# A change to a kernel

A Trainium2 kernel in raw Bass. Each change is traced through the code before it is run; then its result is given, and at the end why.

## The inputs

From the reference program:

~~~python
D_MODEL = 1024
BATCH = 1
SEQ = 512
DEPTH = 1
GRID_W = 64
CTX_LEN = 256
NA_HEADS = 8
NA_HEAD_DIM = 64
NA_WIDTH = NA_HEADS * NA_HEAD_DIM
NA_KH = 8
NA_KW = 16
NA_QB_W = 16
NA_KB_W = NA_QB_W + NA_KW
NA_NCB = GRID_W // NA_QB_W
HG_HEADS = 4
HG_DK = 128
HG_WIDTH = HG_HEADS * HG_DK
HG_CHUNK = 64
MIX_WIDTH = NA_WIDTH + HG_WIDTH
IN_COLS = 3 * NA_WIDTH + 5 * HG_WIDTH
PEER_HEADS = 8
PEER_NKEYS = 128
PEER_EXPERTS = PEER_NKEYS * PEER_NKEYS
PEER_TOPK = 16
PEER_DQ = 256
PEER_BLOCK = 128
N_MOD = 6
EPS = 1e-6
DEPTH_2 = 2
N_MEM = 256
HEAD_DIM = 64
N_MEM_HEADS = 4
MEM_WIDTH = N_MEM_HEADS * HEAD_DIM
CONV_WIDTH = D_MODEL - MEM_WIDTH
CONV_K = 3
N_Q_HEADS = CONV_WIDTH // HEAD_DIM
N_KV_HEADS = 4
GROUP = N_Q_HEADS // N_KV_HEADS
Q_WIDTH = N_Q_HEADS * HEAD_DIM
KV_WIDTH = N_KV_HEADS * HEAD_DIM
A_PROJ = 3 * CONV_WIDTH + MEM_WIDTH
B_PROJ = Q_WIDTH + MEM_WIDTH
WINDOW = 128
BLOCK = 128
REL_BUCKETS = 32
REL_MAX_DIST = 128
N_A = DEPTH_2 // 2
N_B = DEPTH_2 - N_A
def setup_inputs(seed=0):
    out = dict(first_inputs(seed))
    for name, value in second_inputs(seed + 1).items():
        if name != "x":
            out[name + "_2"] = value
    return out
def setup_inputs(seed=0):
    import zlib
    import numpy as np
    out = dict(_drawn_inputs(seed))
    spreads = {}
    factors = {'b_mod': 3.397,
     'norm1': 3.205,
     'na_rpb': 8.0,
     'hg_lb': 3.259,
     'hg_norm': 4.134,
     'kv_norm_2': 6.553,
     'b_sinks_2': 8.0,
     'mem_norm_2': 8.0}
    for name, (base, spread) in spreads.items():
        noise = np.random.default_rng([zlib.crc32(name.encode()), seed]).standard_normal(out[name].shape)
        drawn = base * np.exp(spread * noise) if base else spread * noise
        out[name] = jnp.asarray(drawn.astype(out[name].dtype))
    for name, factor in factors.items():
        out[name] = (out[name] * factor).astype(out[name].dtype)
    return out
~~~

## The kernel

This version passes the check below. Parts that the changes do not touch are left out, as marked.

~~~python
from contextlib import ExitStack
import numpy as np
import concourse.bass as bass
from concourse import mybir
from concourse.alu_op_type import AluOpType as ALU
ACT = mybir.ActivationFunctionType
AX = mybir.AxisListType
F32 = mybir.dt.float32
F32R = mybir.dt.float32r
U32 = mybir.dt.uint32
ds = bass.ds
P = 128
D, T, L, MEM = 1024, 512, 256, 256
KC = D // P
TT, LT = T // P, L // P
# ... lines 16 to 19 left out
HG_H, DK = 4, 128
CH = 128
NCH = T // CH
LEVELS = 7
# ... lines 24 to 42 left out
class Chain:
    def __init__(self, engine, sem):
        self.engine, self.sem, self.done, self.turn = engine, sem, 0, 0
# ... lines 46 to 49 left out
    def loop(self, i, per):
        self.before, self.per, self.turn, self.done = self.done, per, i * per + self.done, 0
    def end(self, turns):
        assert self.done == self.per, (self.done, self.per)
        self.done, self.turn = self.before + turns * self.per, 0
def program(nc, io, out):
    whole = ExitStack()
    def sb(name, shape, dt=F32, on=whole):
        return on.enter_context(nc.sbuf_tensor(name, shape, dt))
    def sem(name):
        return whole.enter_context(nc.semaphore(name))
    ps = whole.enter_context(nc.psum_tensor("ps", [P, 8, 512], F32))
# ... lines 62 to 64 left out
    hT = sb("hT", [P, KC, T])
# ... lines 66 to 74 left out
    wslot = wring[:, :].rearrange("p (s k n) -> p s k n", s=6, k=KC)
    SLOTS = 6
    w_landed = [sem(f"w_landed{u}") for u in range(SLOTS)]
    mm_done = [sem(f"mm_done{u}") for u in range(SLOTS)]
    evacuated = [sem(f"evacuated{u}") for u in range(SLOTS)]
    landed, turns, left = [0] * SLOTS, [1] * SLOTS, [1] * SLOTS
# ... lines 81 to 83 left out
        for dst, src in pieces:
            sp.dma_start(dst, src).then_inc(w_landed[u], 16)
    def weights_in(pe, u, it, pieces=1):
        pe.wait_ge(w_landed[u], 16 * (landed[u] + pieces * (it + 1)))
    def project(pe, u, it, bank, rhs, pieces=1):
# ... lines 89 to 101 left out
    hi_ready = [sem(f"hi_ready{u}") for u in range(SPLIT)]
    split_done = [sem(f"split_done{u}") for u in range(SPLIT)]
    rhs_hi_ready, rhs_ready = sem("rhs_hi_ready"), sem("rhs_ready")
# ... lines 105 to 109 left out
    def load_split(sp, u, t, *pieces):
        sp.wait_ge(split_done[u], splits[u] + t)
        sp.nop(nofuse=True)
        for dst, src in pieces:
            sp.dma_start(dst, src).then_inc(w_landed[u], 16)
    def split_hi(act, parts, u, t, pieces=1):
        weights_in(act, u, t, pieces)
        act.wait_ge(mm_done[u], turns[u] + t)
        act.activation(parts[0][:, u, :, :], wslot[:, u, :, :], ACT.Copy).then_inc(hi_ready[u], 1)
    def split_lo(dve, parts, u, t):
        dve.wait_ge(hi_ready[u], his[u] + t + 1)
        dve.tensor_tensor(parts[1][:, u, :, :], wslot[:, u, :, :], parts[0][:, u, :, :].bitcast(F32), ALU.subtract).then_inc(split_done[u], 1)
    def rhs_hi(act, parts, src):
        for k in range(KC):
            act.activation(parts[2][:, k, :], src[:, k, :], ACT.Copy).then_inc(rhs_hi_ready, 1)
    def rhs_lo(dve, parts, src):
        for k in range(KC):
            dve.wait_ge(rhs_hi_ready, rhs_chunks[0] + k + 1)
            dve.tensor_tensor(parts[3][:, k, :], src[:, k, :], parts[2][:, k, :].bitcast(F32), ALU.subtract).then_inc(rhs_ready, 1)
    def product(pe, parts, u, t, bank, hi, lo, n=KC, chunk_in=None):
# ... lines 130 to 137 left out
        mm.then_inc(mm_done[u], 1)
# ... lines 139 to 146 left out
    norm_squared, norm_summed, norm_meaned, norm_rooted, norm_scaled, norm_chain = [sem(f"norm_{s}") for s in ("squared", "summed", "meaned", "rooted", "scaled", "chain")]
    norms = dict(parts=0, scaled=0)
    def rms_block(name, parts, eps):
        base, scaled_before = norms["parts"], norms["scaled"]
        with ExitStack() as local:
            sq = sb(f"{name}_sq", [P, KC, T], on=local)
            with nc.Block() as block:
                @block.scalar
                def _(act):
                    done = scaled_before
                    for n, (src, N, outs) in enumerate(parts, base):
                        if n > base:
                            act.wait_ge(norm_summed, n)
                        for h in range(2):
                            act.activation(sq[:, 4 * h:4 * h + 4, 0:N], src[:, 4 * h:4 * h + 4, :], ACT.Square).then_inc(norm_squared, 1)
# ... lines 162 to 180 left out
                def _(dve):
                    link = Chain(dve, norm_chain)
                    link.done = base
                    for n, (src, N, outs) in enumerate(parts, base):
# ... lines 185 to 188 left out
                        for dst, gain, shift in outs:
                            for k in range(KC):
                                dve.scalar_tensor_tensor(dst[:, k, :], src[:, k, :], gain(k), rstd[:, 0:N], ALU.mult, ALU.mult).then_inc(norm_scaled, 1)
        norms["parts"] += len(parts)
        norms["scaled"] += KC * sum(len(outs) for _, _, outs in parts)
    att_scored, att_logit_ready, att_exp_ready, att_prob_ready, att_turned, att_pT_ready, att_weighted = [
        sem(f"att_{x}") for x in ("scored", "logit_ready", "exp_ready", "prob_ready", "turned", "pT_ready", "weighted")]
    att_units = [1]
    class Attention:
# ... lines 198 to 206 left out
        def end(self, turns):
            att_units[0] += self.n * turns
# ... lines 209 to 274 left out
    def att_act(act, a, i, after=lambda v: None):
        for u in range(a.n + a.lag):
# ... lines 277 to 283 left out
            if u >= a.lag:
# ... lines 285 to 288 left out
                act.activation(a.pT[:, v % 2, 0:n], turn_bank(a, v)[:, 0:n],
                               ACT.Copy).then_inc(att_pT_ready, 1)
# ... lines 291 to 301 left out
    lb = sb("lb", [P, 2, 2, HG_H])
    ctx_mem = ExitStack()
    with ctx_mem:
        ctxT = sb("ctxT", [P, KC, L], on=ctx_mem)
        na_stack = ctx_mem.enter_context(ExitStack())
        na_bias = sb("na_bias", [P, NA_H, 16, GRID_W], on=na_stack)
        with ExitStack() as local:
# ... lines 309 to 320 left out
            consts_in, rows_in, rpb_in = sem("consts_in"), sem("rows_in"), sem("rpb_in")
            tok_in = [sem(f"tok_in{n}") for n in range(TT + 2 * LT)]
            rows_turned, silu_ready = sem("rows_turned"), sem("silu_ready")
            x_turned, x_ready = sem("x_turned"), sem("x_ready")
            rpb_turned, rpb_ready, rpb_spread, bias_ready = sem("rpb_turned"), sem("rpb_ready"), sem("rpb_spread"), sem("bias_ready")
            scr_written, bias_in = sem("scr_written"), sem("bias_in")
            na_zero, setup_v, cT_ready = sem("na_zero"), sem("setup_v"), sem("cT_ready")
# ... lines 328 to 330 left out
            with nc.Block() as block:
                @block.sync
                def _(sp):
                    for dst, name in ((ident, "ident"), (spread, "spread"), (inbucket, "inbucket"), (farmask, "farmask"), (ones, "ones")):
                        sp.dma_start(dst[:, :], io["const_" + name]).then_inc(consts_in, 16)
# ... lines 336 to 340 left out
                    for n in range(TT + 2 * LT):
                        src, r = ((io["x"], n) if n < TT else (io["ctx"], n - TT) if n < TT + LT else (io["mem"], n - TT - LT))
                        sp.dma_start(tok[:, n, :], src[r * P:(r + 1) * P, :]).then_inc(tok_in[n], 16)
# ... lines 344 to 364 left out
                def _(pe):
                    for u in range(SLOTS):
                        pe.sem_inc(mm_done[u], 1)
                        pe.sem_inc(evacuated[u], 1)
                    for u in range(SPLIT):
                        pe.sem_inc(split_done[u], 1)
                    for credit in (att_scored, att_logit_ready, att_exp_ready, att_prob_ready, att_turned, att_pT_ready, att_weighted):
                        pe.sem_inc(credit, 1)
# ... lines 373 to 392 left out
                    with pe.Fori(0, 6 * KC // 2 // MS) as i:
                        for u in range(MS):
# ... lines 395 to 399 left out
                            mm.then_inc(mm_done[u], 1)
                @block.scalar
                def _(act):
                    act.wait_ge(cT_ready, 1)
                    act.activation(cT[:, :, :], cT[:, :, :], ACT.Silu).then_inc(silu_ready, 1)
                @block.vector
                def _(dve):
# ... lines 407 to 417 left out
                    for g, (t0, k) in enumerate(groups):
                        dve.wait_ge(x_turned, g + 1)
                        dst = (xT[:, k, :] if t0 == 0 else (ctxT if t0 == TT else memT)[:, k:k + 2, :].rearrange("p k n -> p (k n)"))
                        dve.tensor_copy(dst, ps[:, g % 4, :]).then_inc(x_ready, 1)
                    for u in range(MS):
                        dve.wait_ge(mm_done[u], turns[u] + 6 * KC // 2 // MS)
# ... lines 424 to 439 left out
        with ExitStack() as local:
# ... lines 441 to 446 left out
            evac_qkv, pair_out, mask_in, na_v = sem("na_evac"), sem("na_pair_out"), sem("na_mask_in"), sem("na_chain")
# ... lines 448 to 457 left out
            with nc.Block() as block:
                @block.sync
                def _(sp):
                    sp.dma_start(colmask[:, :], io["const_colmask"]).then_inc(mask_in, 16)
                    with sp.Fori(0, PAIRS) as i:
                        for u in range(3):
                            load_weights(sp, u, i, (wslot[:, u, :, :], weights(io["w_in"], i * P + u * NA_H * DH)))
                @block.tensor
                def _(pe):
                    pe.sem_inc(evac_qkv, 5)
                    pe.sem_inc(pair_out, 1)
                    with pe.Fori(0, PAIRS) as i:
                        pe.wait_ge(att_logit_ready, a.at(i))
                        pe.wait_ge(evac_qkv, 5 * i + 5)
                        for u, (bank, rhs) in enumerate([(ps[:, 0, :], hT), (ps[:, 1, :], hT)]):
                            weights_in(pe, u, i)
                            for k in range(KC):
                                mm = pe.matmul(bank, wslot[:, u, k, :], rhs[:, k, :], start=k == 0, stop=k == KC - 1)
                            if u == 0:
                                mm.then_inc(mm_done[0], 1)
                        for k in range(KC):
                            mm = pe.matmul(ps[:, 2, 0:L], wslot[:, 1, k, :], ctxT[:, k, :], start=k == 0, stop=k == KC - 1)
                        mm.then_inc(mm_done[1], 1)
                        weights_in(pe, 2, i)
                        for t in range(TT + LT):
                            src, c = (hT, t) if t < TT else (ctxT, t - TT)
                            bank = ps[:, 3, t * P:(t + 1) * P] if t < TT else ps[:, 2, L + c * P:L + (c + 1) * P]
                            for k in range(KC):
                                mm = pe.matmul(bank, src[:, k, c * P:(c + 1) * P], wslot[:, 2, k, :], start=k == 0, stop=k == KC - 1)
                        mm.then_inc(mm_done[2], 1)
# ... lines 488 to 490 left out
                def _(act):
                    with act.Fori(0, PAIRS) as i:
                        act.wait_ge(att_weighted, a.at(i))
                        act.wait_ge(mm_done[0], turns[0] + i + 1)
                        act.activation(qT[:, :], ps[:, 0, :], ACT.Copy, scale=DH ** -0.5).then_inc(evac_qkv, 1)
                        act.wait_ge(mm_done[2], turns[2] + i + 1)
                        act.activation(kT[:, T:T + L], ps[:, 2, 0:L], ACT.Copy).then_inc(evac_qkv, 1)
                        act.activation(v[:, TT:TT + LT, :].rearrange("p t n -> p (t n)"), ps[:, 2, L:2 * L], ACT.Copy).then_inc(evac_qkv, 1)
                        att_act(act, a, i)
                        act.wait_ge(att_weighted, a.at(i) + a.n)
                        act.activation(yT[:, i, :], ps[:, 6, :], ACT.Copy).then_inc(pair_out, 1)
                @block.vector
                def _(dve):
# ... lines 504 to 506 left out
                    with dve.Fori(0, PAIRS) as i:
                        link.loop(i, att_links(a) + 1)
# ... lines 509 to 512 left out
                        dve.wait_ge(mm_done[1], turns[1] + i + 1)
                        dve.tensor_copy(kT[:, 0:T], ps[:, 1, :]).then_inc(evac_qkv, 1)
                        dve.wait_ge(mm_done[2], turns[2] + i + 1)
                        dve.tensor_copy(v[:, 0:TT, :].rearrange("p t n -> p (t n)"), ps[:, 3, :]).then_inc(evac_qkv, 1)
                        att_dve(dve, a, i, link, zeros)
                    link.end(PAIRS)
            end_ring(3, PAIRS)
            a.end(PAIRS)
        na_stack.close()
        with ExitStack() as local:
# ... lines 523 to 525 left out
            gate = sb("hg_gate", [P, T], on=local)
            v = sb("hg_v", [P, TT + LT, P], on=local)
            f = sb("hg_f", [P, 2, T + L], on=local)
            key = sb("hg_key", [P, 2, T + L], on=local)
            b = sb("hg_b", [P, 2, T + L], on=local)
            cut = sb("hg_cut", [P, LEVELS, T], on=local)
            kd = sb("hg_kd", [P, T + L], on=local)
            eb = sb("hg_eb", [P, 2, T], on=local)
            qe = sb("hg_qe", [P, 2, T], on=local)
            kdT = sb("hg_kdT", [P, TT + LT, P], on=local)
            masked = sb("hg_masked", [P, 2, LEVELS + 1, CH], on=local)
            at_ = sb("hg_at", [P, 2, NCH, CH], on=local)
# ... lines 538 to 546 stand in the diff
                                                                       sem("hg_meaned"), sem("hg_rooted"), sem("hg_head_done"))
            COL0 = 3 * NA_H * DH
            HW = HG_H * DK
            order = [list(range(NCH)), list(range(NCH))[::-1]]
            last_of = [lambda c: c * CH + CH - 1, lambda c: c * CH]
            def halves(x, n, d):
                half = CH >> (n + 1)
                y = x.rearrange("p (b e j) -> p b e j", e=2, j=half)
                lo, hi = y[:, :, 0, :], y[:, :, 1, :]
                return (hi, lo, lo[:, :, half - 1:half]) if d == 0 else (lo, hi, hi[:, :, 0:1])
            with nc.Block() as block:
                @block.sync
                def _(sp):
# ... lines 560 to 593 stand in the diff
                                pe.wait_ge(kdT_ready, 4 * i + 2)
                            for t in range(TT + LT):
                                mm = pe.transpose(ps[:, 4 + t // 4, t % 4 * P:(t % 4 + 1) * P], kd[:, t * P:(t + 1) * P], ident[:, :])
                            mm.then_inc(turned, 1)
                            pe.wait_ge(kdT_ready, 4 * i + 2 * d + 2)
                            if d:
                                pe.wait_ge(states_ready, 2 * i + 1)
                            for c in order[d][:-1]:
                                pe.matmul(ps[:, 6, c * P:(c + 1) * P], kdT[:, c, :], v[:, c, :], start=True, stop=True)
                            c = order[d][-1]
# ... lines 604 to 610 stand in the diff
                                pe.wait_ge(masked_ready, 8 * i + max(n - 1, 0) + 1)
                                for l in range(LEVELS + 1):
# ... lines 613 to 620 stand in the diff
                                mm = pe.matmul(ps[:, 7, c * CH:(c + 1) * CH], state[:, d, c, :], qe[:, d, c * CH:(c + 1) * CH], start=False, stop=d == 1)
# ... lines 622 to 656 stand in the diff
                    dve.wait_ge(lb_ready, 1)
# ... lines 658 to 670 stand in the diff
                        link(last)
                        dve.tensor_scalar(key[:, :, :], f[:, :, :], -1.0, 1.0, ALU.mult, ALU.add).then_inc(gates, 1)
                        dve.wait_ge(logs, i + 1)
                        for d in range(2):
                            go_ctx = go[:, 1, 0:1].broadcast_to([P, L])
                            flip = (lambda x: x) if d == 0 else (lambda x: x[:, ::-1])
                            dve.tensor_tensor_scan(flip(b[:, d, 0:T]), flip(go[:, d, :]), flip(f[:, d, 0:T]), 0.0, ALU.mult, ALU.add)
                            last = dve.tensor_tensor_scan(flip(b[:, d, T:T + L]), go_ctx, flip(f[:, d, T:T + L]), 0.0, ALU.mult, ALU.add)
                        link(last)
                        for d in range(2):
                            b4 = b[:, d, 0:T].rearrange("p (c j) -> p c j", j=CH)
                            end = b4[:, :, CH - 1:CH] if d == 0 else b4[:, :, 0:1]
                            ctx_end = b[:, d, T + L - 1:T + L] if d == 0 else b[:, d, T:T + 1]
                            if d:
                                dve.wait_ge(turned, 2 * i + 1)
                            dve.tensor_tensor(kd[:, 0:T].rearrange("p (c j) -> p c j", j=CH), end.broadcast_to([P, NCH, CH]), b4, ALU.subtract)
                            dve.tensor_tensor(kd[:, T:T + L], ctx_end.broadcast_to([P, L]), b[:, d, T:T + L], ALU.subtract).then_inc(args, 1)
                            if d:
                                dve.wait_ge(multiplied, 8 * i + 4)
                            for l in range(LEVELS):
                                bq, bk, mid = halves(b[:, d, 0:T], l, d)
                                oq, ok, _ = halves(cut[:, l, :], l, d)
# ... lines 693 to 695 left out
                            last.then_inc(args, 1)
                            dve.wait_ge(exps, 6 * i + 3 * d + 1)
                            dve.tensor_tensor(kd[:, :], kd[:, :], key[:, d, :], ALU.mult).then_inc(kd_ready, 1)
                            dve.wait_ge(exps, 6 * i + 3 * d + 2)
                            dve.tensor_tensor(qe[:, d, :], eb[:, d, :], q[:, :], ALU.mult)
                            dve.wait_ge(exps, 6 * i + 3 * d + 3)
                            for l in range(LEVELS):
                                oq, ok, _ = halves(cut[:, l, :], l, d)
# ... lines 704 to 707 left out
                            last.then_inc(cuts, 1)
                            dve.wait_ge(states_summed, 2 * i + d + 1)
                            c0 = order[d][0]
                            link(dve.tensor_copy(state[:, d, c0, :], ps[:, 6, order[d][-1] * P:(order[d][-1] + 1) * P]))
                            for n, c in enumerate(order[d][:-1]):
                                nxt = order[d][n + 1]
                                e = last_of[d](c)
                                ins = dve.scalar_tensor_tensor(state[:, d, nxt, :], state[:, d, c, :], eb[:, d, e:e + 1],
                                                               ps[:, 6, c * P:(c + 1) * P], ALU.mult, ALU.add)
                                if n < NCH - 2:
                                    link(ins)
                            ins.then_inc(states_ready, 1)
                            for c in range(NCH):
                                n = NCH * d + c
                                dve.wait_ge(multiplied, 8 * i + n + 1)
                                link(dve.tensor_tensor(masked[:, n % 2, :, :].rearrange("p l t -> p (l t)"), ps[:, 2 * (n % 2):2 * (n % 2) + 2, :].rearrange("p b n -> p (b n)"),
                                                       pairs[:, d, :, :].rearrange("p l t -> p (l t)"), ALU.mult))
                                dve.tensor_reduce(at_[:, d, c, :], masked[:, n % 2, :, :].rearrange("p l t -> p t l"), AX.X, ALU.add).then_inc(masked_ready, 1)
                        dve.wait_ge(summed, i + 1)
                        dve.tensor_scalar(rstd[:, :], ps[:, 6, :], 1.0 / DK, EPS1, ALU.mult, ALU.add).then_inc(meaned, 1)
                        dve.wait_ge(rooted, i + 1)
# ... lines 729 to 735 stand in the diff
        with ExitStack() as local:
            parts = split_buffers(local, name)
            with nc.Block() as block:
                @block.sync
                def _(sp):
                    with sp.Fori(0, turns_) as i:
                        for u in range(per):
                            load_split(sp, u, i, *tiles(u, i * (per * P) + u * P))
                @block.tensor
                def _(pe):
                    for u in range(per):
                        product(pe, parts, u, 0, ps[:, u, :], parts[2], parts[3], chunk_in=rhs_in(pe) if u == 0 else None)
                    with pe.Fori(1, turns_) as i:
# ... lines 749 to 751 left out
                def _(act):
                    rhs_hi(act, parts, yT)
                    with act.Fori(0, turns_) as i:
# ... lines 755 to 757 left out
                def _(dve):
                    def add(u, i):
                        projected(dve, u, i)
                        x = xT[:, ds(i * per + u, 1), :].rearrange("p a t -> p (a t)")
                        if gate is None:
                            dve.tensor_tensor(x, ps[:, u, :], x, ALU.add).then_inc(evacuated[u], 1)
                        else:
                            dve.scalar_tensor_tensor(x, ps[:, u, :], gate(i * per + u), x, ALU.mult, ALU.add).then_inc(evacuated[u], 1)
# ... lines 766 to 768 left out
                    with dve.Fori(1, turns_) as i:
# ... lines 770 to 775 left out
    plain = lambda w: (lambda u, c0: [(wslot[:, u, :, :], weights(w, c0))])
    residual_block("wo", KC, plain(io["w_out"]), 1, lambda j: mod[:, ds(j + 2 * KC, 1), 0])
    rms_block("n2", [(xT, T, [(hT, lambda k: gain2[:, k:k + 1], lambda k: mod[:, 3 * KC + k, 0:1])])], [EPS1])
    with ExitStack() as local:
# ... lines 780 to 807 left out
        h_turned, h_left = sem("pe_h_turned"), sem("pe_h_left")
        with nc.Block() as block:
            @block.tensor
            def _(pe):
                for t in range(TT):
                    if t >= 2:
                        pe.wait_ge(h_left, t - 1)
                    for k in range(KC):
                        mm = pe.transpose(ps[:, 2 * (t % 2) + k // 4, k % 4 * P:(k % 4 + 1) * P], hT[:, k, t * P:(t + 1) * P], ident[:, :])
                    mm.then_inc(h_turned, 1)
            @block.scalar
            def _(act):
                for t in range(TT):
                    act.wait_ge(h_turned, t + 1)
                    act.activation(htok[:, t, :], ps[:, 2 * (t % 2):2 * (t % 2) + 2, :].rearrange("p b n -> p (b n)"), ACT.Copy).then_inc(h_left, 1)
        land = [sem(f"pe_land{k}") for k in range(RING)]
        dot_done, v_used, gelu_done, wgt_done, diag_done, added = (sem("pe_dot_done"), sem("pe_v_used"), sem("pe_gelu_done"),
                                                            sem("pe_wgt_done"), sem("pe_diag_done"), sem("pe_added"))
        keys_in, keys_turned, q_ready, scored, s_ready, top_done = (sem("pe_keys_in"), sem("pe_keys_turned"), sem("pe_q_ready"),
                                                            sem("pe_scored"), sem("pe_s_ready"), sem("pe_top_done"))
        soft_arg, soft_exp, idx_ready, pe_v, iota_in = sem("pe_soft_arg"), sem("pe_soft_exp"), sem("pe_idx_ready"), sem("pe_chain"), sem("pe_iota_in")
# ... lines 829 to 837 left out
        with nc.Block() as block:
            @block.sync
            def _(sp):
                sp.dma_start(iota16[:, :], io["const_iota16"]).then_inc(iota_in, 16)
                def load_head(r, head):
# ... lines 843 to 845 left out
                    sp.dma_start(keys[:, :, :], io["keys"][ds(head * (2 * P), 2 * P), :].rearrange("(s k) d -> k s d", s=2)).then_inc(keys_in, 16)
# ... lines 847 to 869 left out
            def _(pe):
                def route(r):
                    pe.wait_ge(q_ready, r * 3)
                    for side in range(2):
# ... lines 874 to 876 left out
                        mm.then_inc(mm_done[side], 1)
# ... lines 878 to 896 left out
                pe.sem_inc(v_used, CREDIT)
# ... lines 898 to 904 left out
            def _(act):
                def route(r):
                    for side in range(2):
                        act.wait_ge(mm_done[side], turns[side] + r + 1)
                        act.activation(qT[:, side, :], ps[:, 4 + side, :], ACT.Copy).then_inc(q_ready, 1)
                    act.wait_ge(keys_turned, r + 1)
                    act.activation(keysT[:, :, :].rearrange("p s n -> p (s n)"), ps[:, 6, 0:2 * P], ACT.Copy).then_inc(q_ready, 1)
                    act.wait_ge(scored, r + 1)
                    act.wait_ge(top_done, r)
                    for side in range(2):
                        act.activation(s[:, side, :, :].rearrange("p t n -> p (t n)"), ps[:, 6 + side, :], ACT.Copy).then_inc(s_ready, 1)
                def route_exp(r):
                    act.wait_ge(soft_arg, r + 1)
                    act.activation(soft[:, :, :], soft[:, :, :], ACT.Exp).then_inc(soft_exp, 1)
# ... lines 919 to 921 left out
                def diags(h, t):
                    act.wait_ge(wgt_done, h * TT + t + 1)
                    for k in range(TOPK):
                        n = t * TOPK + k
                        act.wait_ge(v_used, h * PER + (n + 1 + CREDIT - DIAGS))
                        act.activation(diag[:, k % DIAGS, :], ident[:, :], ACT.Copy, scale=wgt[:, n:n + 1]).then_inc(diag_done, 1)
# ... lines 928 to 943 left out
            def _(dve):
                link = Chain(dve, pe_v)
                tiles = [(side, t) for side in range(2) for t in range(TT)]
# ... lines 947 to 1016 left out
                dve.sem_inc(added, 2)
# ... lines 1018 to 1044 left out
        o_turned, o_left = sem("pe_o_turned"), sem("pe_o_left")
# ... lines 1046 to 1060 left out
    def memory_attention(name, layer, w_q, q0):
        PAIRS = 2
        with ExitStack() as local:
# ... lines 1064 to 1067 left out
            evac, pair_out, chain = sem(f"{name}_evac"), sem(f"{name}_pair_out"), sem(f"{name}_chain")
# ... lines 1069 to 1073 left out
            with nc.Block() as block:
# ... lines 1075 to 1080 left out
                def _(pe):
                    pe.sem_inc(pair_out, 1)
                    with pe.Fori(0, PAIRS) as i:
                        pe.wait_ge(att_logit_ready, a.at(i))
                        for u, rhs, n in ((0, hT, T), (1, memT, MEM)):
# ... lines 1086 to 1088 left out
                            mm.then_inc(mm_done[u], 1)
# ... lines 1090 to 1093 left out
                        mm.then_inc(mm_done[2], 1)
# ... lines 1095 to 1097 left out
                def _(act):
                    with act.Fori(0, PAIRS) as i:
                        act.wait_ge(att_weighted, a.at(i))
                        projected(act, 0, i)
                        act.activation(qT[:, :], ps[:, 0, :], ACT.Copy, scale=DH ** -0.5).then_inc(evac, 1)
                        att_act(act, a, i)
                        act.wait_ge(att_weighted, a.at(i) + a.n)
                        act.activation(yT[:, i + CONV // P, :], ps[:, 6, :], ACT.Copy).then_inc(pair_out, 1)
# ... lines 1106 to 1120 left out
    def feed_forward(name, layer):
# ... lines 1122 to 1127 left out
        TURNS = t0
        with ExitStack() as local:
# ... lines 1130 to 1134 left out
            hid_hi_ready, hid_ready = sem(f"{name}_hid_hi_ready"), sem(f"{name}_hid_ready")
            rows = slice(layer * D, (layer + 1) * D)
            with nc.Block() as block:
# ... lines 1138 to 1162 left out
                def _(act):
# ... lines 1164 to 1166 left out
                    for kind, f0, n, b, count in stages:
                        def turn(i, last):
                            t = i + b
                            if kind == "in":
                                for m in range(per):
                                    projected(act, 2 * m, t)
                                    act.activation(half[:, m, :], ps[:, 2 * m, :], ACT.Silu).then_inc(evacuated[2 * m], 1)
# ... lines 1174 to 1181 left out
                        end = b + count == TURNS
# ... lines 1183 to 1187 left out
                def _(dve):
# ... lines 1189 to 1191 left out
                    for kind, f0, n, b, count in stages:
# ... lines 1193 to 1211 left out
                        end = b + count == TURNS
# ... lines 1213 to 1383 left out
    with ExitStack() as local:
        rows = sb("out_rows", [P, TT, D], on=local)
        turned, rows_ready, stored = sem("out_turned"), sem("out_ready"), sem("out_stored")
# ... lines 1387 to 1450 left out
def kernel(**inputs):
# ... lines 1452 to 1455 left out
    for name, a in layout(inputs).items():
        arrays[f"in_{name}"] = a
        io[name] = nc.dram_tensor(f"in_{name}", a.shape, mybir.dt.from_np(a.dtype), kind="ExternalInput").ap()
# ... lines 1459 to 1462 left out
~~~

## The check

Each version is built for the chip and then run in the instruction-level simulator with its race detector on. The run must end, and the outputs must be finite and agree with the reference within bounds. A version can fail by a data race, a semaphore race, a deadlock, NaN or inf, wrong values, a read of memory that it has not written, or a refusal by the build. The simulator fills memory that was never written with NaN and refuses most reads of bytes that still belong to an earlier tile.

## Change 1, to the kernel above

~~~diff
--- before.py
+++ after.py
@@ -538,9 +538,13 @@
             state = sb("hg_state", [P, 2, NCH, P], on=local)
             cur = sb("hg_cur", [P, 5], on=local)
             sq = sb("hg_sq", [P, T], on=local)
+            next_q = sb("hg_next_q", [P, T], on=local)
+            next_f = sb("hg_next_f", [P, 2, T + L], on=local)
+            next_v = sb("hg_next_v", [P, TT + LT, P], on=local)
+            next_g = sb("hg_next_g", [P, T], on=local)
             consts_in, hg_v, lb_ready = sem("hg_consts_in"), sem("hg_chain"), sem("hg_lb_ready")
             HG_LINKS = 1 + 1 + 1 + 2 * (1 + (NCH - 2) + NCH) + 2
-            evac_hg, gates, logs, args, exps, cuts = sem("hg_evac"), sem("hg_gates"), sem("hg_logs"), sem("hg_args"), sem("hg_exps"), sem("hg_cuts")
+            staged, v_copied, gates, logs, args, exps, cuts = sem("hg_staged"), sem("hg_v_copied"), sem("hg_gates"), sem("hg_logs"), sem("hg_args"), sem("hg_exps"), sem("hg_cuts")
             multiplied, masked_ready, kd_ready, turned, kdT_ready, states_summed = (sem("hg_multiplied"), sem("hg_masked_ready"), sem("hg_kd_ready"),
                                                                            sem("hg_turned"), sem("hg_kdT_ready"), sem("hg_states_summed"))
             states_ready, read_out, squared, summed, meaned, rooted, head_done = (sem("hg_states_ready"), sem("hg_read_out"), sem("hg_squared"), sem("hg_summed"),
@@ -560,34 +564,42 @@
                     sp.dma_start(pairs[:, :, :, :].rearrange("p a l t -> p (a l t)"), io["const_pairs"]).then_inc(consts_in, 16)
                     sp.dma_start(go[:, :, :].rearrange("p a t -> p (a t)"), io["const_go"]).then_inc(consts_in, 16)
                     with sp.Fori(0, HG_H) as i:
-                        for u in range(5):
+                        for u in (0, 1, 3, 4, 2):
                             load_weights(sp, u, i, (wslot[:, u, :, :], weights(io["w_in"], i * DK + (COL0 + u * HW))))
+                STAGED = 8
                 @block.tensor
                 def _(pe):
-                    pe.sem_inc(head_done, 1)
-                    pe.sem_inc(masked_ready, 1)
-                    with pe.Fori(0, HG_H) as i:
-                        pe.wait_ge(head_done, i + 1)
-                        for u, bank in ((0, 0), (1, 1), (2, 2)):
-                            weights_in(pe, u, i)
+                    def project_rows(r, u, bank, ctx):
+                        weights_in(pe, u, r)
+                        for k in range(KC):
+                            mm = pe.matmul(bank, wslot[:, u, k, :], hT[:, k, :], start=k == 0, stop=k == KC - 1)
+                        if ctx is not None:
                             for k in range(KC):
-                                mm = pe.matmul(ps[:, bank, :], wslot[:, u, k, :], hT[:, k, :], start=k == 0, stop=k == KC - 1)
-                            if u:
-                                for k in range(KC):
-                                    mm = pe.matmul(ps[:, 3, (u - 1) * L:u * L], wslot[:, u, k, :], ctxT[:, k, :], start=k == 0, stop=k == KC - 1)
-                            mm.then_inc(mm_done[u], 1)
-                        weights_in(pe, 3, i)
-                        for t in range(TT + LT):
+                                mm = pe.matmul(ctx, wslot[:, u, k, :], ctxT[:, k, :], start=k == 0, stop=k == KC - 1)
+                        mm.then_inc(mm_done[u], 1)
+                    def project_v(r, tiles):
+                        for t in tiles:
+                            if t == 0:
+                                weights_in(pe, 3, r)
                             src, c = (hT, t) if t < TT else (ctxT, t - TT)
-                            bank = ps[:, 4, t * P:(t + 1) * P] if t < TT else ps[:, 5, c * P:(c + 1) * P]
+                            bank = ps[:, 7, t * P:(t + 1) * P] if t < TT else ps[:, 5, L + c * P:L + (c + 1) * P]
                             for k in range(KC):
                                 mm = pe.matmul(bank, src[:, k, c * P:(c + 1) * P], wslot[:, 3, k, :], start=k == 0, stop=k == KC - 1)
-                        mm.then_inc(mm_done[3], 1)
-                        weights_in(pe, 4, i)
-                        for k in range(KC):
-                            mm = pe.matmul(ps[:, 6, :], wslot[:, 4, k, :], hT[:, k, :], start=k == 0, stop=k == KC - 1)
-                        mm.then_inc(mm_done[4], 1)
-                        pe.wait_ge(evac_hg, 4 * i + 4)
+                            if t == TT + LT - 1:
+                                mm.then_inc(mm_done[3], 1)
+                    def project_q_forward(r):
+                        project_rows(r, 0, ps[:, 0, :], None)
+                        project_rows(r, 1, ps[:, 1, :], ps[:, 3, 0:L])
+                    def project_g(r):
+                        pe.wait_ge(staged, STAGED * r + 5)
+                        project_rows(r, 4, ps[:, 7, :], None)
+                    def project_backward(r):
+                        pe.wait_ge(staged, STAGED * r + 6)
+                        project_rows(r, 2, ps[:, 7, :], ps[:, 5, L:2 * L])
+                    def head(i, more):
+                        if more:
+                            project_q_forward(i + 1)
+                        pe.wait_ge(head_done, i + 1)
                         for d in range(2):
                             pe.wait_ge(kd_ready, 2 * i + d + 1)
                             if d:
@@ -604,7 +616,13 @@
                             for t in range(LT):
                                 mm = pe.matmul(ps[:, 6, c * P:(c + 1) * P], kdT[:, TT + t, :], v[:, TT + t, :], start=t == 0, stop=t == LT - 1)
                             mm.then_inc(states_summed, 1)
+                            if more and d == 0:
+                                project_v(i + 1, [0, 1])
+                            if more and d == 1:
+                                project_backward(i + 1)
                             pe.wait_ge(cuts, 2 * i + d + 1)
+                            if more and d == 0:
+                                pe.wait_ge(staged, STAGED * (i + 1) + 3)
                             for c in range(NCH):
                                 n = NCH * d + c
                                 tok_ = slice(c * CH, (c + 1) * CH)
@@ -613,8 +631,14 @@
                                     lhs, rhs = (cut[:, l, tok_], cut[:, l, tok_]) if l < LEVELS else (key[:, d, tok_], q[:, tok_])
                                     mm = pe.matmul(ps[:, 2 * (n % 2) + l // 4, (l % 4) * P:(l % 4 + 1) * P], lhs, rhs, start=True, stop=True)
                                 mm.then_inc(multiplied, 1)
+                                if more and d == 0:
+                                    project_v(i + 1, [c + 2])
+                            if more and d == 0:
+                                project_g(i + 1)
                         pe.wait_ge(masked_ready, 8 * i + 9)
                         pe.wait_ge(states_ready, 2 * i + 2)
+                        if more:
+                            pe.wait_ge(staged, STAGED * (i + 1) + STAGED)
                         for c in range(NCH):
                             for d in range(2):
                                 pe.matmul(ps[:, 7, c * CH:(c + 1) * CH], v[:, c, :], at_[:, d, c, :], start=d == 0, stop=False)
@@ -622,35 +646,85 @@
                         mm.then_inc(read_out, 1)
                         pe.wait_ge(squared, i + 1)
                         pe.matmul(ps[:, 6, :], ones[:, :], sq[:, :], start=True, stop=True).then_inc(summed, 1)
+                    pe.sem_inc(head_done, 1)
+                    pe.sem_inc(masked_ready, 1)
+                    pe.sem_inc(read_out, 1)
+                    project_q_forward(0)
+                    project_v(0, range(TT + LT))
+                    project_g(0)
+                    project_backward(0)
+                    with pe.Fori(0, HG_H - 1) as i:
+                        head(i, True)
+                    head(HG_H - 1, False)
                 @block.scalar
                 def _(act):
-                    act.activation(lb[:, 0, :, :], lb[:, 0, :, :], ACT.Sigmoid).then_inc(lb_ready, 1)
-                    with act.Fori(0, HG_H) as i:
+                    def stage_rows(r, u, dst, src, ctx_dst=None):
+                        act.wait_ge(mm_done[u], turns[u] + r + 1)
+                        act.activation(dst, src, ACT.Copy).then_inc(staged, 1)
+                        if ctx_dst is not None:
+                            act.activation(ctx_dst, ps[:, 3, 0:L] if u == 1 else ps[:, 5, L:2 * L], ACT.Copy).then_inc(staged, 1)
+                    def stage_q(r):
+                        stage_rows(r, 0, next_q[:, :], ps[:, 0, :])
+                    def stage_forward(r):
+                        stage_rows(r, 1, next_f[:, 0, 0:T], ps[:, 1, :], next_f[:, 0, T:])
+                    def stage_v(r):
+                        stage_rows(r, 3, next_v[:, 0:TT, :].rearrange("p t n -> p (t n)"), ps[:, 7, :],
+                                   next_v[:, TT:, :].rearrange("p t n -> p (t n)"))
+                    def stage_g(r):
+                        stage_rows(r, 4, next_g[:, :], ps[:, 7, :])
+                    def stage_backward(r):
+                        stage_rows(r, 2, next_f[:, 1, 0:T], ps[:, 7, :], next_f[:, 1, T:])
+                    def decays(i, d):
+                        act.wait_ge(args, 4 * i + 2 * d + 1)
+                        act.activation(kd[:, :], kd[:, :], ACT.Exp).then_inc(exps, 1)
+                        act.activation(eb[:, d, :], b[:, d, 0:T], ACT.Exp).then_inc(exps, 1)
+                    def cut_decays(i, d):
+                        act.wait_ge(args, 4 * i + 2 * d + 2)
+                        act.activation(cut[:, :, :], cut[:, :, :], ACT.Exp).then_inc(exps, 1)
+                    def turned_keys(i, d):
+                        act.wait_ge(turned, 2 * i + d + 1)
+                        if d:
+                            act.wait_ge(states_summed, 2 * i + 1)
+                        act.activation(kdT[:, 0:TT, :].rearrange("p t n -> p (t n)"), ps[:, 4, :], ACT.Copy).then_inc(kdT_ready, 1)
+                        act.activation(kdT[:, TT:, :].rearrange("p t n -> p (t n)"), ps[:, 5, 0:LT * P], ACT.Copy).then_inc(kdT_ready, 1)
+                    def head(i, more):
+                        act.wait_ge(staged, STAGED * i + STAGED)
+                        act.activation(q[:, :], next_q[:, :], ACT.Silu)
+                        act.activation(f[:, :, :], next_f[:, :, :], ACT.Sigmoid).then_inc(gates, 1)
                         act.wait_ge(head_done, i + 1)
-                        act.wait_ge(mm_done[0], turns[0] + i + 1)
-                        act.activation(q[:, :], ps[:, 0, :], ACT.Silu).then_inc(evac_hg, 1)
-                        act.wait_ge(mm_done[4], turns[4] + i + 1)
-                        act.activation(gate[:, :], ps[:, 6, :], ACT.Silu).then_inc(evac_hg, 1)
-                        for d in range(2):
-                            act.activation(f[:, d, 0:T], ps[:, 1 + d, :], ACT.Sigmoid)
-                        act.activation(f[:, :, T:T + L], ps[:, 3, :].rearrange("p (d n) -> p d n", d=2), ACT.Sigmoid).then_inc(gates, 1)
+                        act.activation(gate[:, :], next_g[:, :], ACT.Silu)
                         act.wait_ge(gates, 2 * i + 2)
                         act.activation(f[:, :, :], f[:, :, :], ACT.Ln).then_inc(logs, 1)
-                        for d in range(2):
-                            act.wait_ge(args, 4 * i + 2 * d + 1)
-                            act.activation(kd[:, :], kd[:, :], ACT.Exp).then_inc(exps, 1)
-                            act.activation(eb[:, d, :], b[:, d, 0:T], ACT.Exp).then_inc(exps, 1)
-                            act.wait_ge(args, 4 * i + 2 * d + 2)
-                            act.activation(cut[:, :, :], cut[:, :, :], ACT.Exp).then_inc(exps, 1)
-                            act.wait_ge(turned, 2 * i + d + 1)
-                            if d:
-                                act.wait_ge(states_summed, 2 * i + 1)
-                            act.activation(kdT[:, 0:TT, :].rearrange("p t n -> p (t n)"), ps[:, 4, :], ACT.Copy).then_inc(kdT_ready, 1)
-                            act.activation(kdT[:, TT:, :].rearrange("p t n -> p (t n)"), ps[:, 5, 0:LT * P], ACT.Copy).then_inc(kdT_ready, 1)
-                        act.wait_ge(read_out, i + 1)
+                        decays(i, 0)
+                        if more:
+                            stage_q(i + 1)
+                        cut_decays(i, 0)
+                        if more:
+                            stage_forward(i + 1)
+                        turned_keys(i, 0)
+                        if more:
+                            act.wait_ge(v_copied, i + 1)
+                            stage_v(i + 1)
+                        decays(i, 1)
+                        if more:
+                            stage_g(i + 1)
+                        cut_decays(i, 1)
+                        turned_keys(i, 1)
+                        if more:
+                            stage_backward(i + 1)
+                        act.wait_ge(read_out, i + 2)
                         act.activation(sq[:, :], ps[:, 7, :], ACT.Square).then_inc(squared, 1)
                         act.wait_ge(meaned, i + 1)
                         act.activation(rstd[:, :], rstd[:, :], ACT.Sqrt).then_inc(rooted, 1)
+                    act.activation(lb[:, 0, :, :], lb[:, 0, :, :], ACT.Sigmoid).then_inc(lb_ready, 1)
+                    stage_q(0)
+                    stage_forward(0)
+                    stage_v(0)
+                    stage_g(0)
+                    stage_backward(0)
+                    with act.Fori(0, HG_H - 1) as i:
+                        head(i, True)
+                    head(HG_H - 1, False)
                 @block.vector
                 def _(dve):
                     link = Chain(dve, hg_v)
@@ -658,13 +732,12 @@
                     link(dve.tensor_scalar(lb[:, 1, :, :], lb[:, 0, :, :], -1.0, 1.0, ALU.mult, ALU.add))
                     lbs = lb[:, :, :, :].rearrange("p e d h -> p (e d) h")
                     dve.wait_ge(consts_in, 32)
-                    with dve.Fori(0, HG_H) as i:
-                        link.loop(i, HG_LINKS)
+                    def head(i):
                         dve.tensor_copy(cur[:, 0:4], lbs[:, :, ds(i, 1)].rearrange("p a h -> p (a h)"))
                         link(dve.tensor_copy(cur[:, 4:5], vA[:, ds(i + ROWS_A["hg_norm"], 1)]))
-                        dve.wait_ge(mm_done[3], turns[3] + i + 1)
-                        dve.tensor_copy(v[:, 0:TT, :].rearrange("p t n -> p (t n)"), ps[:, 4, :]).then_inc(evac_hg, 1)
-                        dve.tensor_copy(v[:, TT:, :].rearrange("p t n -> p (t n)"), ps[:, 5, 0:LT * P]).then_inc(evac_hg, 1)
+                        dve.wait_ge(read_out, i + 1)
+                        dve.wait_ge(staged, STAGED * i + 5)
+                        dve.tensor_copy(v[:, :, :], next_v[:, :, :]).then_inc(v_copied, 1)
                         dve.wait_ge(gates, 2 * i + 1)
                         for d in range(2):
                             last = dve.tensor_scalar(f[:, d, :], f[:, d, :], cur[:, 2 + d:3 + d], cur[:, d:d + 1], ALU.mult, ALU.add)
@@ -729,7 +802,11 @@
                         link(dve.reciprocal(rstd[:, :], rstd[:, :]))
                         link(dve.scalar_tensor_tensor(sq[:, :], ps[:, 7, :], cur[:, 4:5], rstd[:, :], ALU.mult, ALU.mult))
                         dve.tensor_tensor(yT[:, ds(i + NA_H * DH // P, 1), :].rearrange("p a t -> p (a t)"), sq[:, :], gate[:, :], ALU.mult).then_inc(head_done, 1)
-                    link.end(HG_H)
+                    with dve.Fori(0, HG_H - 1) as i:
+                        link.loop(i, HG_LINKS)
+                        head(i)
+                    link.end(HG_H - 1)
+                    head(HG_H - 1)
             end_ring(5, HG_H)
     def residual_block(name, n, tiles, pieces, gate):
         per, turns_ = SPLIT, n // SPLIT
~~~

### Trace

1. Hunks in order.
 - Declarations: adds `next_q` [P,512], `next_f` [P,2,768], `next_v` [P,6,128] and `next_g` [P,512]. `evac_hg` becomes `staged` and `v_copied`.
 - Sync: load order becomes 0, 1, 3, 4, 2.
 - PE: the projections become helpers. q uses bank 0, forward f uses bank 1 and bank 3 [0:256], v uses bank 7 and bank 5 [256:512], g uses bank 7, and backward f uses bank 7 and bank 5 [256:512]. Round 0 is a prologue and round i+1 runs inside head i. `read_out` gets a credit, and three looped heads precede one peeled head.
 - ACT: copies out to `next_*`, then runs Silu and Sigmoid from there. `read_out` is awaited at i+2.
 - DVE: v comes from `next_v`, and the last head is peeled.

2. Space. The new buffers cost 2048 + 6144 + 3072 + 2048 = 13312 bytes per partition. The printed hg buffers (f, key and b 6 KiB each, cut 14, masked 8 and so on) come to about 85 KiB with `pairs` and `go`, so about 98 KiB now. Residents such as hT 16, ctxT 8 and wring 24 add to this, but several declarations are left out, so the exact total cannot be formed. An estimate with xT, yT and memT stays below about 208 KiB. One extra semaphore is added; the total number is not visible. No overflow shows.

3. `staged` count. One round gives q 1, forward 2, v 2, g 1, backward 2 = 8 = `STAGED`. Within a round, q is 1, f 2, its context 3, v 4, context v 5, g 6, backward 7 and 8. `project_g` waits for 8r+5 and `project_backward` for 8r+6. Both are exact for reusing bank 7 and bank 5's upper half.

4. Prologue. PE writes banks 0, 1, 3, then 7 and 5, then waits for staged 5. ACT's `stage_q(0)`, `stage_forward(0)` and `stage_v(0)` need only mm_done of slots 0, 1 and 3, already issued. g follows at 5 and backward at 6, and staged reaches 8. ACT's ctx source is `ps[:, 3, 0:L] if u == 1`, otherwise bank 5 [L:2L], which suits u=3 and u=2. No cycle exists here.

5. Are banks 0, 1 and 3 free when head i calls `project_q_forward(i + 1)` before its `head_done` wait? At i=0, staged 6 has passed, so ACT read them. At i=1, head 0 ended with `masked_ready` >= 9, which is credit 1 plus all eight reductions, each behind its multiply out of banks 0 to 3. The looped i=2 is the same with 17. Meanwhile DVE may read banks 6 and 7 for the previous head, which are different banks.

6. Could d=0 scores overwrite unread q or f? PE waits for `STAGED * (i + 1) + 3`, 11 for i=0. ACT supplies these between `decays(i, 0)` and `turned_keys(i, 0)`. They depend on args of d=0 and projections already issued. DVE supplies args 4i+1 and 4i+2 without d=0 scores. The suspicion closes.

7. Bank 7 at `project_v(i + 1, [0, 1])`. The last reader was DVE's `scalar_tensor_tensor(sq, ps[:, 7, :]...)` of head i-1, before `head_done` i+1, which PE has waited for. At i=0 it was `stage_backward(0)`. ACT's `staged >= 8` precedes its Sigmoid, then gates, DVE args and `kd_ready`, then PE. Closed.

8. Bank 5 is shared by halves. The Trainium skill's PSUM page says a collision is per bank and quadrant, even on disjoint columns, so columns alone do not protect it.
 - v tiles 4 and 5 come at c=2 and 3 of d=0. ACT's read of 0:256 finished before `kdT_ready` 4i+2, which PE took before the state matmuls.
 - d=1 transposes come after `project_g`, whose staged 8(i+1)+5 covers the upper half read.
 - `project_backward(i + 1)` comes after `kdT_ready` 4i+4, covering ACT's second lower read.
 - Next head's transposes follow staged 8(i+1)+8.
 At i=0 the values are 2, 13, 4, 16. Every pair is ordered.

9. Bank 7 in turn: v read (13), g written and read (14), backward written and read (15, 16), then the read-out after `STAGED * (i + 1) + STAGED` = 16. Bank 6 keeps its state waits. Each projection completes its accumulation group before another starts in that bank, so `start` cannot clear an open group.

10. Deadlock in head i. PE finishes issuing v during the d=0 scores, then waits for 8(i+1)+5. ACT reaches `stage_v` after `turned_keys(i, 0)`; `v_copied` i+1 came early in DVE's head. ACT's `decays(i, 1)` needs args 4i+3, which needs DVE's d=0 masks, whose multiplies are issued before `project_g`. `stage_g` needs PE's g, issued after staged 13. `turned_keys(i, 1)` needs transposes, whose `kd_ready` needs only exps 6i+4. PE's backward waits for staged 14, which precedes `cut_decays(i, 1)`. The final wait for 16 needs mm_done[2], already issued. No circle appears.

11. `q` and `f` are now written before ACT waits for `head_done`. Does a previous reader remain? DVE read q for qe and cuts before `cuts`, and PE read q in scores. ACT ended head i-1 on `read_out` >= i+1, after PE's waits for both. `f` was last read by the scans, before args. The gate write stays behind `head_done`; its reader is DVE's final multiply. Closed.

12. v's new writer. DVE copies after `read_out` i+1 (credit for head 0, head 0's read-out for i=1) and staged 8i+5, so v is neither read by old matmuls nor sourced unwritten. PE formerly waited for `evac_hg`, now removed. v now reaches PE through `kd_ready`, whose producer follows the copy on DVE's FIFO with link waits between. ACT's overwrite of `next_v` waits for `v_copied` i+1.

13. Same-engine staging. ACT waits for staged 8i+8 before reading `next_*`. `next_q` and `next_f` are rewritten after gates and args round trips behind their readers. `next_g` is rewritten after logs and args. Reads are complete by then.

14. Counts. `read_out` ends at 5, and ACT's last wait is 3+2 = 5. mm_done per slot is 1+3 = 4, matching `end_ring(5, HG_H)`. The chain loop ends with `link.end(3)` and the peeled head continues from there; HG_LINKS = 1+1+1+2*7+2 = 19 is unchanged, as link calls are. `v_copied` and `staged` have one incrementing engine each. DVE cannot post `v_copied` i+2 before ACT's wait for i+1, since staged stands between.

15. Weights. Slot reload order matches PE use. Each slot's mm_done follows its last matmul, and v's weights stay until tile 5. The body of `load_weights` is left out.

16. Weighing. No fault is found. The riskiest new access is PE's v projection into bank 5's upper half beside ACT's kdT reads, closed by `pe.wait_ge(kdT_ready, 4 * i + 2 * d + 2)` and, in the reverse direction, by staged 8r+5. Remaining doubt lies in unseen space and semaphore totals. The forecast is a pass.

Verdict before the run: it passes the check (chance of passing: 87 in 100).

### Result

The version passed the check.

## Why change 1 passed

A near version failed with a data race:

~~~text
RaceCondition: Single-core race (core 0)
READ(hg_next_f) without proper synchronization with prior op WRITE(hg_next_f) which is Activation instruction #114, but this READ is only synchronized with Activation instructions through #113.
Prior Instruction I-1728 : ACT Activation wait:S[mm_done2]>=14 out=[dt.float32@hg_next_f_set+768:[[1536, 128], [1, 512]]] in=[dt.float32@ps_set+3584:[[4096, 128], [1, 512]], 0, 1, 0] func=ActivationFunctionType.Copy  update:S[hg_staged]++1
Current Instruction I-1736 : ACT Activation out=[dt.float32@hg_f_set:[[1536, 128], [1, 1536]]] in=[dt.float32@hg_next_f_set:[[1536, 128], [1, 1536]], 0, 1, 0] func=ActivationFunctionType.Sigmoid  update:S[hg_gates]++1
~~~

From that version to this one:

~~~diff
--- before.py
+++ after.py
@@ -689,4 +689,5 @@
                         act.activation(kdT[:, TT:, :].rearrange("p t n -> p (t n)"), ps[:, 5, 0:LT * P], ACT.Copy).then_inc(kdT_ready, 1)
                     def head(i, more):
+                        act.wait_ge(staged, STAGED * i + STAGED)
                         act.activation(q[:, :], next_q[:, :], ACT.Silu)
                         act.activation(f[:, :, :], next_f[:, :, :], ACT.Sigmoid).then_inc(gates, 1)
~~~

The easiest place to break is the first head on ScalarE. `stage_backward(0)` writes `next_f[:, 1, 0:T]` and then `next_f[:, 1, T:]`. The Sigmoid of `head(0, True)` follows on the same queue and reads all of `next_f`. The line `act.wait_ge(staged, STAGED * i + STAGED)` waits for `staged` 8, which counts both copies.

The near version lacks only that line, and its message names exactly this pair: I-1728, the Copy from bank 7 into `hg_next_f_set+768`, and I-1736, the Sigmoid. "Only synchronized ... through #113" fits the code. Before that copy ACT waits for `mm_done[2]`, which PE produces after `staged` 6, so the six earlier copies are proven complete and copies seven and eight are not.

Later heads have a second cover. PE waits for `STAGED * (i + 1) + STAGED` before the read-out, and ACT ends the head on `read_out` >= i+2. So the printed pair is likely head 0.

The rule, that queue order on one engine does not by itself order a write before a read, comes from the message. The Trainium skill's VectorE page says likewise that AWS's compiler treats a same-engine read-after-write as needing a semaphore, and measured a stale ScalarE case. The near version on a chip: not run.

The trace in hindsight. The forecast was right. Step 13 decided it, with "ACT waits for staged 8i+8 before reading `next_*`"; the near run confirms that this wait carries weight. Step 16 ranked bank 5 as riskiest instead, and step 13 did not work out that head 0 depends on this line alone.



Steps 2 and 15 rested on left-out lines: the resident buffers, the semaphore total and the body of `load_weights`. The pass settles these doubts for the build and the simulator: the space fits, the semaphores suffice, and no deadlock or bank 5 race was reported. It settles nothing about the chip.

To carry over. When a change makes one engine write a staging buffer and then read it back, check the first trip after the prologue for a semaphore wait that counts the last staging write. In later trips another engine's round trip may cover the pair, while the first may have none.
